# Adaptive-norm modulation columns and the final RMSNorm tail: seeded reductions, work moved between engines, last output tile split in 256-column pieces

A Trainium2 kernel in raw Bass, reviewed for correctness before it was run.

## The reference

~~~python
import jax, jax.numpy as jnp
from jax import lax
import numpy as np
D_MODEL = 1024
BATCH = 1
SEQ = 512
DEPTH = 1
D_MIX = D_MODEL
D_ATTN = D_MIX // 2
D_CONV = D_MIX - D_ATTN
N_HEADS = 8
HEAD_DIM = D_ATTN // N_HEADS
CONV_WIDTH = 3
MOBA_BLOCK = 256
MOBA_TOPK = 3
Q_CHUNK = 64
ROPE_THETA = 10000.0
EPS = 1e-6
NEG = -1e30
kernel_name = "hymba_moba_shortconv_adaln_block"
def rmsnorm(x, g):
    xf = x.astype(jnp.float32)
    y = xf * lax.rsqrt(jnp.mean(xf * xf, axis=-1, keepdims=True) + EPS)
    return (y * g.astype(jnp.float32)).astype(x.dtype)
def rope(t, positions):
    half = HEAD_DIM // 2
    inv_freq = ROPE_THETA ** (-jnp.arange(half, dtype=jnp.float32) / half)
    ang = positions.astype(jnp.float32)[..., None] * inv_freq
    cos = jnp.cos(ang)[:, :, None, :]
    sin = jnp.sin(ang)[:, :, None, :]
    t1 = t[..., :half].astype(jnp.float32)
    t2 = t[..., half:].astype(jnp.float32)
    out = jnp.concatenate([t1 * cos - t2 * sin, t2 * cos + t1 * sin], axis=-1)
    return out.astype(t.dtype)
def moba_attention(q, k, v):
    B, H, S, Dh = q.shape
    nb = -(-S // MOBA_BLOCK)
    s_pad = nb * MOBA_BLOCK
    pad = [(0, 0), (0, 0), (0, s_pad - S), (0, 0)]
    q = jnp.pad(q, pad)
    k = jnp.pad(k, pad)
    v = jnp.pad(v, pad)
    kb = k.reshape(B, H, nb, MOBA_BLOCK, Dh)
    vb = v.reshape(B, H, nb, MOBA_BLOCK, Dh)
    scale = Dh ** -0.5
    n_sel = min(MOBA_TOPK, nb - 1)
    k_mean = jnp.mean(kb.astype(jnp.float32), axis=3)
    n_chunks = s_pad // Q_CHUNK
    q_chunks = q.reshape(B, H, n_chunks, Q_CHUNK, Dh).transpose(2, 0, 1, 3, 4)
    b_ix = jnp.arange(B)[:, None, None]
    h_ix = jnp.arange(H)[None, :, None]
    blk_ids = jnp.arange(nb)
    def chunk(args):
        ci, qc = args
        q_pos = ci * Q_CHUNK + jnp.arange(Q_CHUNK)
        own = (ci * Q_CHUNK) // MOBA_BLOCK
        k_own = lax.dynamic_index_in_dim(kb, own, axis=2, keepdims=False)
        v_own = lax.dynamic_index_in_dim(vb, own, axis=2, keepdims=False)
        k_pos = own * MOBA_BLOCK + jnp.arange(MOBA_BLOCK)
        logit_own = jnp.einsum('bhqd,bhld->bhql', qc, k_own,
                               preferred_element_type=jnp.float32) * scale
        logit_own = jnp.where(k_pos[None, :] <= q_pos[:, None], logit_own, NEG)
        if n_sel == 0:
            p_own = jax.nn.softmax(logit_own, axis=-1).astype(v.dtype)
            return jnp.einsum('bhql,bhld->bhqd', p_own, v_own)
        gate = jnp.einsum('bhqd,bhnd->bhqn', qc.astype(jnp.float32), k_mean)
        gate = jnp.where(blk_ids < own, gate, NEG)
        _, sel = lax.top_k(gate, n_sel)
        valid = sel < own
        sel_flat = sel.reshape(B, H, Q_CHUNK * n_sel)
        k_sel = kb[b_ix, h_ix, sel_flat].reshape(B, H, Q_CHUNK, n_sel, MOBA_BLOCK, Dh)
        v_sel = vb[b_ix, h_ix, sel_flat].reshape(B, H, Q_CHUNK, n_sel, MOBA_BLOCK, Dh)
        logit_past = jnp.einsum('bhqd,bhqnld->bhqnl', qc, k_sel,
                                preferred_element_type=jnp.float32) * scale
        logit_past = jnp.where(valid[..., None], logit_past, NEG)
        logit_past = logit_past.reshape(B, H, Q_CHUNK, n_sel * MOBA_BLOCK)
        logits = jnp.concatenate([logit_past, logit_own], axis=-1)
        p = jax.nn.softmax(logits, axis=-1).astype(v.dtype)
        p_past = p[..., :n_sel * MOBA_BLOCK].reshape(B, H, Q_CHUNK, n_sel, MOBA_BLOCK)
        p_own = p[..., n_sel * MOBA_BLOCK:]
        return (jnp.einsum('bhqnl,bhqnld->bhqd', p_past, v_sel)
                + jnp.einsum('bhql,bhld->bhqd', p_own, v_own))
    out = lax.map(chunk, (jnp.arange(n_chunks), q_chunks))
    out = out.transpose(1, 2, 0, 3, 4).reshape(B, H, s_pad, Dh)
    return out[:, :, :S]
def short_gated_conv(b_gate, c_gate, h, w_conv):
    u = c_gate * h
    y = lax.conv_general_dilated(
        u, w_conv[:, None, :], window_strides=(1,), padding=[(CONV_WIDTH - 1, 0)],
        dimension_numbers=('NWC', 'WIO', 'NWC'), feature_group_count=u.shape[-1])
    return b_gate * y
def setup_inputs(seed: int = 0) -> dict:
    key = jax.random.key(seed)
    ks = jax.random.split(key, 13)
    d_in_cols = 4 * D_ATTN + 4 * D_CONV
    x = jax.random.normal(ks[0], (BATCH, SEQ, D_MODEL), jnp.float32)
    c = jax.random.normal(ks[1], (BATCH, D_MODEL), jnp.float32)
    offsets = jax.random.randint(ks[2], (BATCH, 1), 0, 1024, dtype=jnp.int32)
    positions = jnp.arange(SEQ, dtype=jnp.int32)[None, :] + offsets
    w_ada = jax.random.normal(ks[3], (D_MODEL, 3 * D_MODEL), jnp.float32) * (0.5 * D_MODEL ** -0.5)
    b_ada = 0.01 * jax.random.normal(ks[4], (3 * D_MODEL,), jnp.float32)
    g_norm = 1.0 + 0.02 * jax.random.normal(ks[5], (D_MODEL,), jnp.float32)
    w_in = jax.random.normal(ks[6], (D_MODEL, d_in_cols), jnp.float32) * D_MODEL ** -0.5
    w_conv = jax.random.normal(ks[7], (CONV_WIDTH, D_CONV), jnp.float32) * CONV_WIDTH ** -0.5
    g_attn_out = 1.0 + 0.02 * jax.random.normal(ks[8], (D_ATTN,), jnp.float32)
    g_conv_out = 1.0 + 0.02 * jax.random.normal(ks[9], (D_CONV,), jnp.float32)
    w_out = jax.random.normal(ks[10], (D_MIX, D_MODEL), jnp.float32) * D_MIX ** -0.5
    g_final = 1.0 + 0.02 * jax.random.normal(ks[11], (D_MODEL,), jnp.float32)
    return {"x": x, "c": c, "positions": positions, "w_ada": w_ada, "b_ada": b_ada,
            "g_norm": g_norm, "w_in": w_in, "w_conv": w_conv, "g_attn_out": g_attn_out,
            "g_conv_out": g_conv_out, "w_out": w_out, "g_final": g_final}
def reference(x, c, positions, w_ada, b_ada, g_norm, w_in, w_conv, g_attn_out,
              g_conv_out, w_out, g_final):
    B, S, _ = x.shape
    splits = [D_ATTN, 2 * D_ATTN, 3 * D_ATTN, 4 * D_ATTN,
              4 * D_ATTN + D_CONV, 4 * D_ATTN + 2 * D_CONV, 4 * D_ATTN + 3 * D_CONV]
    for _ in range(DEPTH):
        mod = jax.nn.silu(c) @ w_ada + b_ada
        shift, scale, gate = jnp.split(mod, 3, axis=-1)
        h = rmsnorm(x, g_norm) * (1.0 + scale[:, None, :]) + shift[:, None, :]
        proj = h @ w_in
        q, k, v, z_attn, b_g, c_g, h_c, z_conv = jnp.split(proj, splits, axis=-1)
        q = rope(q.reshape(B, S, N_HEADS, HEAD_DIM), positions).transpose(0, 2, 1, 3)
        k = rope(k.reshape(B, S, N_HEADS, HEAD_DIM), positions).transpose(0, 2, 1, 3)
        v = v.reshape(B, S, N_HEADS, HEAD_DIM).transpose(0, 2, 1, 3)
        y_attn = moba_attention(q, k, v).transpose(0, 2, 1, 3).reshape(B, S, D_ATTN)
        y_attn = rmsnorm(y_attn, g_attn_out) * jax.nn.silu(z_attn)
        y_conv = short_gated_conv(b_g, c_g, h_c, w_conv)
        y_conv = rmsnorm(y_conv, g_conv_out) * jax.nn.silu(z_conv)
        y = jnp.concatenate([y_attn, y_conv], axis=-1) @ w_out
        x = x + gate[:, None, :] * y
    return rmsnorm(x, g_final)
_drawn_inputs = setup_inputs
def setup_inputs(seed=0):
    import zlib
    import numpy as np
    out = dict(_drawn_inputs(seed))
    spreads = {}
    factors = {'b_ada': 6.272, 'g_norm': 7.543, 'g_attn_out': 8.0, 'g_conv_out': 8.0, 'g_final': 2.824}
    for name, (base, spread) in spreads.items():
        noise = np.random.default_rng([zlib.crc32(name.encode()), seed]).standard_normal(out[name].shape)
        drawn = base * np.exp(spread * noise) if base else spread * noise
        out[name] = __import__('jax').numpy.asarray(drawn.astype(out[name].dtype))
    for name, factor in factors.items():
        out[name] = (out[name] * factor).astype(out[name].dtype)
    return out
~~~

## The kernel before

This version passed the check below.

Parts that the change does not touch are left out, as marked.

~~~python
import concourse.bass as bass
from concourse import mybir
from contextlib import ExitStack
F32 = mybir.dt.float32
F32R = mybir.dt.float32r
I32 = mybir.dt.int32
ALU = mybir.AluOpType
ACT = mybir.ActivationFunctionType
P = 128
BANK = 512
HD = 64
TAPS = 3
EPS = 1e-6
MASKED = 1e30
PI = 3.141592653589793
TWO_PI_INV = 1.0 / (2.0 * PI)
ROUND = 1.5 * 2.0 ** 23
PI_BELOW = 3.1415925
C_B, C_GN, C_GA, C_GC, C_WC, C_SIGN, C_INVF, N_PRM = 0, 24, 32, 36, 40, 52, 64, 96
UNITS = ["H0", "B0", "Q1", "K1", "ZC0", "ZA0", "C1", "H1", "B1", "ZC1", "Q2", "K2", "ZA1",
         "C2", "H2", "B2", "Q3", "K3", "ZC2", "C3", "H3", "B3", "ZC3", "ZA2", "ZA3"]
U = {name: n for n, name in enumerate(UNITS)}
NU = len(UNITS)
W_CONV0, W_ATTN0, NSLOT = NU, NU + 4, NU + 8
HEAD_W = 896
# ... lines 26 to 34 left out
def build(nc, x, c, pos, prm_d, ada_d, whead_d, wslots_d, gfin_d, out):
    S, D = x.shape
    KT, TT, NP = D // P, S // P, 4
    assert S == BANK and KT == 8 and TT == 4 and D == 2 * BANK
    NADA = KT + 4
    S_AT = {3: 0, 2: 512, 0: 896, 1: 1024}
    T_AT = {0: 0, 1: 512, 3: 896, 2: 1024}
    S_ORDER = [2, 0, 3, 1]
    TRI = 1280
    SB, TB = [2 * BANK, 5 * BANK], 5 * BANK
    V_BANK = [3, 4, 5, 6]
    PIECES = [(0, 0, 512, 5), (0, 512, 1024, 6), (1, 0, 512, 7), (1, 512, 1024, 4), (2, 0, 512, 1),
              (2, 512, 1024, 0), (3, 0, 512, 2), (3, 512, 768, 3), (3, 768, 1024, 5)]
    gate_d = nc.dram_tensor("gate_row", [P, KT], F32, kind="Internal").ap()
    with ExitStack() as ctx:
        cursor = [(nc.sbuf_base + 31) // 32 * 32]
        def at(name, offset, shape, dt=F32):
            return nc.alloc_sbuf_tensor_at(name, [P, *shape], dt, offset=offset)
        def room(size):
# ... lines 54 to 61 left out
        def sem(name):
            return ctx.enter_context(nc.semaphore(name))
# ... lines 64 to 111 left out
        base = cursor[0]
        gate = sb("gate", [D])
        mod_junk = at("mod_junk", base, [D])
        base = cursor[0]
        gfin = sb("gfin", [D])
        c_bc = at("c_bc", base, [D])
        prm = sb("prm", [N_PRM])
        posi = sb("posi", [TT], I32)
        gs, sh, b1 = sb("gs", [KT]), sb("sh", [KT]), sb("b1", [KT])
        acc = sb("acc", [NADA, 2])
        gcol = sb("gcol", [KT])
        ssx, ssx_e, rstd = sb("ssx", [TT]), sb("ssx_e", [TT]), sb("rstd", [TT])
        nhalf = sb("nhalf", [8])
        rmin, psums, prec = sb("rmin", [8]), sb("psums", [8]), sb("prec", [8])
        ssy, rsy = sb("ssy", [2, TT]), sb("rsy", [2, TT])
        ss2, fin_e, fin = sb("ss2", [16]), sb("fin_e", [TT]), sb("fin", [TT])
        assert cursor[0] <= nc.sbuf_usable_end, (cursor[0], nc.sbuf_usable_end)
        ps = ctx.enter_context(nc.psum_tensor("ps", [P, 8 * BANK], F32))
        def bank(b, lo=0, hi=BANK, p0=0, p1=P):
            return ps[p0:p1, b * BANK + lo:b * BANK + hi]
        c_in, pos_in, prm_in, gfin_in = sem("c_in"), sem("pos_in"), sem("prm_in"), sem("gfin_in")
        x_in = [sem(f"x_in{m}") for m in range(TT)]
# ... lines 134 to 153 left out
        y_tmp, y_attn, za_ok, ya_gated = sem("y_tmp"), sem("y_attn"), sem("za_ok"), sem("ya_gated")
        c_copy, u_ok, tap_ok, y_conv = sem("c_copy"), sem("u_ok"), sem("tap_ok"), sem("y_conv")
        zc_ok, yc_gated = sem("zc_ok"), sem("yc_gated")
        READ_BY = {"C": c_copy, "H": u_ok, "B": y_conv, "ZC": zc_ok, "ZA": za_ok}
        sq_ok = [sem("sqc_ok"), sem("sqa_ok")]
        sq_add = [sem("sqc_add"), sem("sqa_add")]
        ssq_out, ssq_ok, rs_ok, diag_ok, bc_out = (sem("ssq_out"), sem("ssq_ok"), sem("rs_ok"), sem("diag_ok"),
                                                   sem("bc_out"))
        y_norm, y_hi, y_lo = sem("y_norm"), sem("y_hi"), sem("y_lo")
        gcol_ok, gate_out, gate_in = sem("gcol_ok"), sem("gate_out"), sem("gate_in")
        acc_out, om_ok, x2_ok, x2_sq, x2_g = sem("acc_out"), sem("om_ok"), sem("x2_ok"), sem("x2_sq"), sem("x2_g")
        last_sq, x2_left = sem("last_sq"), sem("x2_left")
        fin_sum, fin_rs, fin_left, fin_right = sem("fin_sum"), sem("fin_rs"), sem("fin_left"), sem("fin_right")
        def raw_place(r):
            return raw[r % 3], raw_in[r % 3], 16 * (r // 3 + 1)
        def slot_place(n):
            if n >= W_ATTN0:
                return wa_hi[:, n - W_ATTN0, :], wa_lo[:, n - W_ATTN0, :]
            i = (n + 4) % 6
            return w_hi[i][:, :], w_lo[i][:, :]
        def emptied(n):
# ... lines 175 to 188 left out
        def _(sp):
            def load_raw(r, src, wide):
                dst, arrived, _ = raw_place(r)
                if 3 <= r < KT + 3:
                    sp.wait_ge(hw_lo, r - 2)
                elif r >= KT + 3:
                    sp.wait_ge(s_lo, r - KT - 2)
                sp.dma_start(dst[:, 0:wide], src).then_inc(arrived, 16)
            def load_ada(j):
                dst, arrived, _ = ada_place(j)
                if j >= 4:
                    sp.wait_ge(mod_step, 2 * ((j - 4 if j < 10 else j - 2) + 1))
                sp.dma_start(dst[:, :, :], ada_d[j]).then_inc(arrived, 16)
            sp.dma_start(crow[0:1, :], c).then_inc(c_in, 16)
            sp.dma_start(posi[:, :], pos).then_inc(pos_in, 16)
            sp.dma_start(prm[:, :], prm_d).then_inc(prm_in, 16)
            for m in range(TT):
                sp.dma_start(xt[:, m, :], x[m * P:(m + 1) * P, :]).then_inc(x_in[m], 16)
            for two in range(2):
                sp.dma_start(ada[0][:, two, :], ada_d[0, :, two, :]).then_inc(a0_in[two], 16)
            for j in range(KT):
                load_raw(j, whead_d[j], HEAD_W)
                if j + 1 < KT:
                    load_ada(j + 1)
            def heads_together(dst, src, done):
                for of, to in ((0, 0), (32, 64), (64, 32), (96, 96)):
                    sp.dma_start(dst[to:to + 32, :, :].bitcast(F32), src[of:of + 32, :, :].bitcast(F32)).then_inc(done, 16)
            def regroup_q(p):
                sp.wait_ge(q_split, p + 1)
# ... lines 218 to 225 left out
            for n in range(NSLOT):
                load_raw(KT + n, wslots_d[n], D)
                if n in (5, 10, 16, 21):
                    regroup_q((5, 10, 16, 21).index(n))
                if n in (5, 10, 17, 22):
                    regroup_k((5, 10, 17, 22).index(n))
                if n in (2, 3, 14, 15):
                    load_ada({2: 8, 3: 9, 14: 10, 15: 11}[n])
                if n == 20:
                    sp.wait_ge(gcol_ok, 1)
                    sp.dma_start(gate_d, gcol[:, :]).then_inc(gate_out, 16)
                if n == NU - 1:
                    sp.wait_ge(gate_out, 16)
                    sp.dma_start(gate[:, :], gate_d.rearrange("p k -> (p k)").partition_broadcast(P)).then_inc(gate_in, 16)
                    sp.wait_ge(mod_step, 2 * NADA)
                    sp.dma_start(gfin[:, :], gfin_d.partition_broadcast(P)).then_inc(gfin_in, 16)
            sp.wait_ge(scores, 3 * 2 * NP)
            for m in range(TT):
                sp.dma_start(x2[:, m, :], x[m * P:(m + 1) * P, :]).then_inc(x2_in[m], 16)
            for m in range(TT - 1):
                sp.wait_ge(fin_left, m + 1)
                sp.wait_ge(fin_right, m + 1)
                sp.dma_start(out[m * P:(m + 1) * P, :], x2[:, m, :]).then_inc(out_done, 16)
            m = TT - 1
            sp.wait_ge(fin_right, m + 1)
            sp.dma_start(out[m * P:(m + 1) * P, BANK:], x2[:, m, BANK:]).then_inc(out_done, 16)
            sp.wait_ge(out_done, 16 * TT)
            sp.wait_ge(out_left, 16)
        @block.scalar
        def _(act):
            act.wait_ge(c_in, 16)
            nc.scalar.activation(crow[0:1, :], crow[0:1, :], ACT.Silu).then_inc(c_silu, 1)
            def square_x(m):
                act.wait_ge(x_in[m], 16)
                if m:
                    act.wait_ge(x_sq, m)
                nc.scalar.activation(x_junk[:, :], xt[:, m, :], ACT.Square, scale=D ** -0.5,
                                     accum_out=ssx[:, m:m + 1]).then_inc(x_sq, 1)
            def head_w(j):
                src, arrived, count = raw_place(j)
                act.wait_ge(arrived, count)
                if j >= 4:
                    act.wait_ge(chunk_done, j - 3)
                nc.scalar.activation(w_hi[j % 4][:, 0:HEAD_W], src[:, 0:HEAD_W], ACT.Copy).then_inc(hw_hi, 1)
            def slot(n):
                src, arrived, count = raw_place(KT + n)
# ... lines 272 to 278 left out
                elif n >= 6:
                    act.wait_ge(unit_out, n - 5)
                nc.scalar.activation(slot_place(n)[0], src[:, :], ACT.Copy).then_inc(s_hi, 1)
            square_x(0)
            square_x(1)
            square_x(2)
            act.wait_ge(angle, angle_steps)
            for src, dst in ((ang, sin_k), (turns, cos_k)):
                nc.scalar.activation(dst[:, :, :].rearrange("p m (r f) -> p m r f", r=4),
                                     src[:, :, :].unsqueeze(2).broadcast_to([P, TT, 4, 32]), ACT.Sin).then_inc(trig_k, 1)
            square_x(3)
            act.wait_ge(x_rstd, TT)
            nc.scalar.activation(xt[:, TT - 1, :], xt[:, TT - 1, :], ACT.Copy, scale=rstd[:, TT - 1:TT]).then_inc(x_norm3, 1)
            act.wait_ge(trig_tr, 1)
            nc.scalar.activation(sin_t[:, :], bank(2), ACT.Copy, scale=prm[:, C_SIGN:C_SIGN + 1]).then_inc(trig_ok, 1)
            for j in range(KT):
                if j:
                    head_w(j)
                act.wait_ge(mod_ok, 2 * j + 2)
                act.wait_ge(x_tr, j + 1)
                if j >= 2:
                    act.wait_ge(hlo_ok, j - 1)
                nc.scalar.activation(h_hi[:, j], bank(0), ACT.Identity, scale=gs[:, j:j + 1],
                                     bias=sh[:, j:j + 1]).then_inc(hhi_ok, 1)
                if j == 0:
                    nc.scalar.activation(cos_t[:, :], bank(3), ACT.Copy).then_inc(trig_ok, 1)
                nc.scalar.activation(h32[:, j % 2], bank(0), ACT.Identity, scale=gs[:, j:j + 1],
                                     bias=sh[:, j:j + 1]).then_inc(h_ok, 1)
                if j >= KT - 2:
                    slot(j - (KT - 2))
            def q_high(p):
                act.wait_ge(rope_r, 2 * p + 1)
                act.wait_ge(dup_q, 64 * p)
                nc.scalar.activation(qt[:, 0], rq[:, :], ACT.Copy, scale=-(HD ** -0.5)).then_inc(q_split, 1)
            def k_high(p):
                act.wait_ge(rope_r, 2 * p + 2)
                act.wait_ge(dup_k, 64 * p)
                nc.scalar.activation(kt[:, 0], rk[:, :], ACT.Copy).then_inc(k_split, 1)
            def value_high(m):
                act.wait_ge(head_out, 3 + m)
                nc.scalar.activation(v2[:, m, :, 0:HD], bank(V_BANK[m]).rearrange("p (h d) -> p h d", d=HD),
                                     ACT.Copy).then_inc(v_hi, 1)
            def copy_c(p):
                if p == 0:
                    act.wait_ge(head_out, 7)
                else:
                    act.wait_ge(unit_out, U[f"C{p}"] + 1)
                    act.wait_ge(u_ok, p)
                nc.scalar.activation(cz[:, :], bank(7 if p == 0 else U[f"C{p}"] % 2), ACT.Copy).then_inc(c_copy, 1)
            def silu(name):
                n, p = U[name], int(name[2])
                to, ok, used = (zc, zc_ok, yc_gated) if name[1] == "C" else (za, za_ok, ya_gated)
                act.wait_ge(unit_out, n + 1)
                act.wait_ge(used, p)
                nc.scalar.activation(to[:, :], bank(n % 2), ACT.Silu).then_inc(ok, 1)
            def exponents(p, h):
                for n, i in enumerate(S_ORDER):
# ... lines 336 to 338 left out
                    nc.scalar.activation(probs[h][:, a:a + w], probs[h][:, a:a + w], ACT.Exp, scale=-1.0,
                                         bias=rmin[:, e:e + 1], accum_out=psums[:, e:e + 1]).then_inc(exps, 1)
            def probs_high(p, h):
                act.wait_ge(p_tr, 2 * p + h + 1)
                act.wait_ge(pv_out, 2 * p + h)
                nc.scalar.activation(pt_hi[:, :], ps[:, TB:TB + TRI], ACT.Copy).then_inc(p_hi, 1)
            def other_half(p, h):
                act.wait_ge(pv_out, 2 * p + h + 1)
                act.wait_ge(y_attn, 2 * p)
                src = bank(2, p0=64, p1=128) if h == 0 else bank(3, p0=0, p1=64)
                nc.scalar.activation(ytmp[64 * h:64 * h + 64, :], src, ACT.Copy).then_inc(y_tmp, 1)
            def square_y(g, p):
                if g == 0:
# ... lines 352 to 356 left out
                if p >= 2:
                    act.wait_ge(sq_add[g], p - 1)
                nc.scalar.activation(sqsum[:, g] if p == 0 else sq[:, g], src, ACT.Square).then_inc(sq_ok[g], 1)
            def y_high(g):
                for p in range(NP):
                    act.wait_ge(y_norm, NP * g + p + 1)
                    nc.scalar.activation(group(g)[1][:, p], group(g)[0][:, p], ACT.Copy).then_inc(y_hi, 1)
            def y_diag(g):
                act.wait_ge(rs_ok, g + 1)
# ... lines 366 to 459 left out
            def square_out(e):
                m, lo, hi, _ = PIECES[e]
                act.wait_ge(x2_ok, e + 1)
                if e:
                    act.wait_ge(x2_sq, e)
                nc.scalar.activation(sq_junk[:, 0:hi - lo], x2[:, m, lo:hi], ACT.Square, scale=D ** -0.5,
                                     accum_out=ss2[:, e:e + 1]).then_inc(x2_sq, 1)
            def scale_left(m):
                act.wait_ge(fin_rs, m + 1)
                if m < TT - 1:
                    act.wait_ge(x2_g, m + 1)
                else:
                    act.wait_ge(x2_left, 1)
                nc.scalar.activation(x2[:, m, 0:BANK], x2[:, m, 0:BANK], ACT.Copy,
                                     scale=fin[:, m:m + 1]).then_inc(fin_left, 1)
            for e in range(len(PIECES) - 1):
                square_out(e)
                if e in (3, 5, 7):
                    scale_left((e - 3) // 2)
            scale_left(TT - 1)
            m = TT - 1
            act.wait_ge(fin_left, TT)
            nc.scalar.dma_start(out[m * P:(m + 1) * P, 0:BANK], x2[:, m, 0:BANK]).then_inc(out_left, 16)
        @block.gpsimd
        def _(pool):
            nc.gpsimd.memset(ident[:, :], 0.0).then_inc(pool_step, 1)
            nc.gpsimd.memset(mask[:, :], 0.0).then_inc(pool_step, 1)
            nc.gpsimd.memset(nhalf[:, :], -0.5).then_inc(pool_step, 1)
            pool.wait_ge(pool_step, 1)
            nc.gpsimd.affine_select(out=ident[:, :], in_=ident[:, :], compare_op=ALU.not_equal, fill=1.0, base=0,
                                    pattern=[[-1, P]], channel_multiplier=1).then_inc(ident_ok, 1)
            pool.wait_ge(pool_step, 3)
            nc.gpsimd.affine_select(out=mask[:, S - P:S], in_=mask[:, S - P:S], compare_op=ALU.is_ge, fill=MASKED,
                                    base=0, pattern=[[-1, P]], channel_multiplier=1).then_inc(mask_ok, 1)
            for m in range(TT):
                pool.wait_ge(x_sq, m + 1)
                nc.gpsimd.tensor_scalar(ssx_e[:, m:m + 1], ssx[:, m:m + 1], EPS, None, ALU.add).then_inc(pool_step, 1)
                pool.wait_ge(pool_step, 4 + m)
                nc.gpsimd.tensor_tensor(rstd[:, m:m + 1], ssx_e[:, m:m + 1], nhalf[:, 0:1], ALU.pow
                                        ).then_inc(x_rstd, 1)
            def slot(n):
                src = raw_place(KT + n)[0]
                hi, lo = slot_place(n)
                pool.wait_ge(s_hi, n + 1)
                nc.gpsimd.tensor_tensor(lo, src[:, :], hi.bitcast(F32), ALU.subtract).then_inc(s_lo, 1)
            def add_square(g, p):
                pool.wait_ge(sq_ok[g], p + 1)
                if p >= 2:
                    pool.wait_ge(sq_add[g], p - 1)
                nc.gpsimd.tensor_tensor(sqsum[:, g], sqsum[:, g], sq[:, g], ALU.add).then_inc(sq_add[g], 1)
            def y_rstd(g):
                pool.wait_ge(ssq_ok, g + 1)
                nc.gpsimd.tensor_tensor(rsy[:, g, :], ssy[:, g, :], nhalf[:, 0:TT], ALU.pow).then_inc(rs_ok, 1)
            def y_low(g):
                for p in range(NP):
                    pool.wait_ge(y_hi, NP * g + p + 1)
                    raw_y, hi, lo = group(g)
                    nc.gpsimd.tensor_tensor(lo[:, p], raw_y[:, p], hi[:, p].bitcast(F32), ALU.subtract
                                            ).then_inc(y_lo, 1)
            pool.wait_ge(mod_step, 2 * KT)
            for n in range(12):
                slot(n)
            add_square(0, 1)
            slot(12)
            slot(13)
            slot(14)
            slot(15)
            add_square(1, 1)
            slot(16)
# ... lines 529 to 550 left out
            for m in range(TT):
                if m < TT - 1:
                    pool.wait_ge(x2_sq, 2 * m + 1)
                    if m == 0:
                        pool.wait_ge(gfin_in, 16)
                    nc.gpsimd.tensor_tensor(x2[:, m, 0:BANK], x2[:, m, 0:BANK], gfin[:, 0:BANK], ALU.mult
                                            ).then_inc(x2_g, 1)
                pool.wait_ge(fin_sum, m + 1)
                nc.gpsimd.tensor_tensor(fin[:, m:m + 1], fin_e[:, m:m + 1], nhalf[:, 0:1], ALU.pow
                                        ).then_inc(fin_rs, 1)
        @block.vector
        def _(dve):
            nc.vector.memset(ones[:, :], 1.0).then_inc(ones_ok, 1)
            nc.vector.memset(u[:, 0:TAPS - 1], 0.0).then_inc(u0_ok, 1)
            steps = [0]
            def step(ins):
                ins.then_inc(angle, 1)
                steps[0] += 1
                dve.wait_ge(angle, steps[0])
            dve.wait_ge(pos_in, 16)
            dve.wait_ge(prm_in, 16)
            nc.vector.tensor_scalar(b1[:, :], prm[:, C_B + KT:C_B + 2 * KT], 1.0, None, ALU.add).then_inc(b1_ok, 1)
            nc.vector.tensor_copy(posf[:, :], posi[:, :]).then_inc(b1_ok, 1)
            dve.wait_ge(b1_ok, 2)
            for m in range(TT):
                ins = nc.vector.tensor_scalar(ang[:, m, :], prm[:, C_INVF:C_INVF + 32], posf[:, m:m + 1], None, ALU.mult)
            step(ins)
            step(nc.vector.tensor_scalar(turns[:, :, :], ang[:, :, :], TWO_PI_INV, ROUND, ALU.mult, ALU.add))
            step(nc.vector.tensor_scalar(turns[:, :, :], turns[:, :, :], ROUND, None, ALU.subtract))
            for piece in pieces:
                step(nc.vector.scalar_tensor_tensor(out=ang[:, :, :], in0=turns[:, :, :], scalar=-piece,
                                                    in1=ang[:, :, :], op0=ALU.mult, op1=ALU.add))
            step(nc.vector.tensor_scalar(ang[:, :, :], ang[:, :, :], PI_BELOW, -PI_BELOW, ALU.min, ALU.max))
            step(nc.vector.scalar_tensor_tensor(out=turns[:, :, :], in0=ang[:, :, :], scalar=-1.0,
                                                in1=ang[:, :, :], op0=ALU.mult, op1=ALU.min))
            nc.vector.tensor_scalar(turns[:, :, :], turns[:, :, :], PI / 2, None, ALU.add).then_inc(angle, 1)
            def mod_half(j, two):
                if j == 0:
                    src = ada[0]
                    dve.wait_ge(a0_in[two], 16)
                else:
                    src, arrived, count = ada_place(j)
                    dve.wait_ge(arrived, count)
                if j == 0:
                    dve.wait_ge(cb_out, 2)
                if j == 1 and two == 0:
                    dve.wait_ge(cb_ok, 2)
                if j or two:
                    dve.wait_ge(mod_step, 2 * j + two)
                c_rows = c_bc[:, :] if j else ps[:, 4 * BANK:6 * BANK]
                dve.tensor_tensor_reduce(mod_junk[:, :], src[:, two, :], c_rows, 1.0, 0.0, ALU.mult, ALU.add,
                                         acc[:, j, two:two + 1]).then_inc(mod_step, 1)
            def mod_column(j, two):
                dve.wait_ge(mod_step, 2 * j + two + 1)
                if two == 0:
                    nc.vector.tensor_scalar(gs[:, j:j + 1], acc[:, j, 0:1], b1[:, j:j + 1],
                                            prm[:, C_GN + j:C_GN + j + 1], ALU.add, ALU.mult).then_inc(mod_ok, 1)
                else:
                    nc.vector.tensor_scalar(sh[:, j:j + 1], acc[:, j, 1:2], prm[:, C_B + j:C_B + j + 1], None,
                                            ALU.add).then_inc(mod_ok, 1)
            def scale_x(m):
                dve.wait_ge(x_rstd, m + 1)
                nc.vector.tensor_scalar(xt[:, m, :], xt[:, m, :], rstd[:, m:m + 1], None, ALU.mult).then_inc(x_norm, 1)
            scale_x(0)
            scale_x(1)
            scale_x(2)
            mod_half(0, 0)
            mod_column(0, 0)
            mod_half(0, 1)
            mod_column(0, 1)
            src, arrived, count = raw_place(0)
            dve.wait_ge(arrived, count)
            nc.vector.tensor_copy(w_hi[0][:, 0:HEAD_W], src[:, 0:HEAD_W]).then_inc(hw_hi0, 1)
            for i in range(2):
                nc.vector.tensor_copy(c_bc[:, i * BANK:(i + 1) * BANK], bank(4 + i)).then_inc(cb_ok, 1)
            for j in range(KT):
                if j:
                    for two in range(2):
                        mod_half(j, two)
                    for two in range(2):
                        mod_column(j, two)
                dve.wait_ge(hw_hi if j else hw_hi0, j if j else 1)
                nc.vector.tensor_tensor(w_lo[j % 4][:, 0:HEAD_W], raw_place(j)[0][:, 0:HEAD_W],
                                        w_hi[j % 4][:, 0:HEAD_W].bitcast(F32), ALU.subtract).then_inc(hw_lo, 1)
                dve.wait_ge(hhi_ok, j + 1)
                dve.wait_ge(h_ok, j + 1)
                nc.vector.tensor_tensor(h_lo[:, j], h32[:, j % 2], h_hi[:, j].bitcast(F32), ALU.subtract
                                        ).then_inc(hlo_ok, 1)
            def rope(name):
                p, k = int(name[1]), name[0] == "K"
# ... lines 641 to 655 left out
                nc.vector.tensor_tensor(m2[0:64, :], bank(b, p0=64, p1=128), sin_t[64:128, :], ALU.mult)
                nc.vector.tensor_tensor(m2[64:128, :], bank(b, p0=0, p1=64), sin_t[0:64, :], ALU.mult).then_inc(rope_m, 1)
                dve.wait_ge(rope_m, count + 1)
                nc.vector.tensor_tensor(to[:, :], m1[:, :], m2[:, :], ALU.add).then_inc(rope_r, 1)
            def q_low(p):
                dve.wait_ge(q_split, p + 1)
# ... lines 662 to 675 left out
            def conv_taps(p):
                dve.wait_ge(c_copy, p + 1)
                dve.wait_ge(unit_out, U[f"H{p}"] + 1)
                if p == 0:
                    dve.wait_ge(u0_ok, 1)
                nc.vector.tensor_tensor(u[:, TAPS - 1:], cz[:, :], bank(U[f"H{p}"] % 2), ALU.mult).then_inc(u_ok, 1)
                dve.wait_ge(u_ok, p + 1)
                if p:
# ... lines 684 to 693 left out
            def conv_out(p):
                dve.wait_ge(tap_ok, 3 * p + 3)
                dve.wait_ge(unit_out, U[f"B{p}"] + 1)
                nc.vector.tensor_tensor(yc[:, :], yc[:, :], bank(U[f"B{p}"] % 2), ALU.mult).then_inc(y_conv, 1)
            def conv_gated(p):
                dve.wait_ge(zc_ok, p + 1)
                dve.wait_ge(y_conv, p + 1)
                nc.vector.scalar_tensor_tensor(out=yc_raw[:, p], in0=yc[:, :], scalar=prm[:, C_GC + p:C_GC + p + 1],
                                               in1=zc[:, :], op0=ALU.mult, op1=ALU.mult).then_inc(yc_gated, 1)
            def least(p, h):
                if p == 0 and h == 0:
# ... lines 705 to 707 left out
                for n, i in enumerate(S_ORDER):
# ... lines 709 to 712 left out
                    dve.tensor_tensor_reduce(probs[h][:, a:a + w], mask[:, S - w:S], ps[:, SB[h] + a:SB[h] + a + w], 1.0,
                                             3.0e38, ALU.add, ALU.min, rmin[:, e:e + 1]).then_inc(row_min, 1)
            def normalise(p, h):
                dve.wait_ge(exps, 8 * p + 4 * h + 4)
# ... lines 717 to 728 left out
            def join_halves(p, h):
                dve.wait_ge(y_tmp, 2 * p + h + 1)
                a, b = 64 * h, 64 * h + 64
                nc.vector.tensor_tensor(ya_raw[a:b, p], ytmp[a:b, :], bank(2 + h, p0=a, p1=b), ALU.add).then_inc(y_attn, 1)
            def attn_gated(p):
                dve.wait_ge(za_ok, p + 1)
                dve.wait_ge(sq_ok[1], p + 1)
                dve.wait_ge(y_attn, 2 * p + 2)
                nc.vector.scalar_tensor_tensor(out=ya_raw[:, p], in0=ya_raw[:, p], scalar=prm[:, C_GA + p:C_GA + p + 1],
                                               in1=za[:, :], op0=ALU.mult, op1=ALU.mult).then_inc(ya_gated, 1)
            def y_sums(g):
                dve.wait_ge(ssq_out, g + 1)
# ... lines 741 to 743 left out
            def y_scaled(g, p):
                dve.wait_ge(bc_out, g + 1)
                dve.wait_ge((yc_gated, ya_gated)[g], p + 1)
                y = group(g)[0][:, p]
                nc.vector.tensor_tensor(y, y, bank((4, 3)[g]), ALU.mult).then_inc(y_norm, 1)
            rope("Q0")
            rope("K0")
# ... lines 751 to 787 left out
            rope("K2")
            join_halves(1, 0)
            probs_low(1, 1)
            k_low(2)
            mod_half(10, 1)
            join_halves(1, 1)
            mod_half(11, 0)
            attn_gated(1)
            mod_half(11, 1)
            dve.wait_ge(mod_step, 2 * NADA)
            nc.vector.tensor_tensor(gcol[:, :], acc[:, KT:, :].rearrange("p a b -> p (a b)"),
                                    prm[:, C_B + 2 * KT:C_B + 3 * KT], ALU.add).then_inc(gcol_ok, 1)
            least(2, 0)
            least(2, 1)
            conv_taps(2)
            normalise(2, 0)
            conv_out(2)
            normalise(2, 1)
            rope("Q3")
            q_low(3)
            probs_low(2, 0)
# ... lines 809 to 833 left out
            def residual(e):
                m, lo, hi, b = PIECES[e]
                dve.wait_ge(acc_out, e + 1)
                if e == 0:
                    dve.wait_ge(gate_in, 16)
                if e < 2 * TT and e % 2 == 0:
                    dve.wait_ge(x2_in[m], 16)
                if e >= 2:
                    dve.wait_ge(x2_ok, e - 1)
                o = om[:, e % 2, 0:hi - lo]
                nc.vector.tensor_tensor(o, bank(b, 0, hi - lo), gate[:, lo:hi], ALU.mult).then_inc(om_ok, 1)
                dve.wait_ge(om_ok, e + 1)
                nc.vector.tensor_tensor(x2[:, m, lo:hi], x2[:, m, lo:hi], o, ALU.add).then_inc(x2_ok, 1)
            def sum_out(m):
                e = 2 * m
                dve.wait_ge(x2_sq, e + 2)
                src = ss2[:, e + 1:e + 2]
                if m == TT - 1:
                    dve.wait_ge(last_sq, 1)
                    dve.wait_ge(gcol_ok, 2)
                    nc.vector.tensor_scalar(fin_e[:, m:m + 1], ss2[:, e + 2:e + 3], ss2[:, 12:13], EPS,
                                            ALU.add, ALU.add).then_inc(fin_sum, 1)
                else:
                    nc.vector.tensor_scalar(fin_e[:, m:m + 1], ss2[:, e:e + 1], ss2[:, e + 1:e + 2], EPS,
                                            ALU.add, ALU.add).then_inc(fin_sum, 1)
            def scale_right(m):
                dve.wait_ge(fin_rs, m + 1)
                if m == 0:
                    dve.wait_ge(gfin_in, 16)
                nc.vector.scalar_tensor_tensor(out=x2[:, m, BANK:], in0=x2[:, m, BANK:], scalar=fin[:, m:m + 1],
                                               in1=gfin[:, BANK:], op0=ALU.mult, op1=ALU.mult).then_inc(fin_right, 1)
            for e in range(len(PIECES)):
                if e == 8:
                    dve.wait_ge(x2_sq, 8)
                    nc.vector.tensor_scalar(ss2[:, 12:13], ss2[:, 6:7], ss2[:, 7:8], None, ALU.add).then_inc(gcol_ok, 1)
                residual(e)
                if e in (2, 4, 6):
                    sum_out((e - 2) // 2)
                if e in (3, 5, 7):
                    scale_right((e - 3) // 2)
                if e == 7:
                    dve.wait_ge(x2_sq, 7)
                    nc.vector.tensor_tensor(x2[:, 3, 0:BANK], x2[:, 3, 0:BANK], gfin[:, 0:BANK], ALU.mult
                                            ).then_inc(x2_left, 1)
            m, lo, hi, _ = PIECES[-1]
            dve.wait_ge(x2_ok, len(PIECES))
            dve.tensor_tensor_reduce(om[:, 1, 0:hi - lo], x2[:, m, lo:hi], x2[:, m, lo:hi], 1.0 / D, 0.0, ALU.mult, ALU.add,
                                     ss2[:, 8:9]).then_inc(last_sq, 1)
            sum_out(TT - 1)
            scale_right(TT - 1)
        @block.tensor
        def _(pe):
            def mm3(o, a_hi, a_lo, b_hi, b_lo, start, stop):
                nc.tensor.matmul(o, a_hi, b_lo, start=start, stop=False)
                nc.tensor.matmul(o, a_lo, b_hi, start=False, stop=False)
                return nc.tensor.matmul(o, a_hi, b_hi, start=False, stop=stop)
            pe.wait_ge(ones_ok, 1)
            pe.wait_ge(c_silu, 1)
            for i in range(2):
                nc.tensor.matmul(bank(4 + i), ones[0:1, :], crow[0:1, i * BANK:(i + 1) * BANK], start=True, stop=True
                                 ).then_inc(cb_out, 1)
            pe.wait_ge(ident_ok, 1)
            pe.wait_ge(mask_ok, 1)
            def keep_warm(w):
                nc.tensor.matmul(bank(7, 0, w), ident[:, :], mask[:, 0:w], start=True, stop=True)
            keep_warm(BANK)
            pe.wait_ge(trig_k, 2)
            for b, src in ((2, sin_k), (3, cos_k)):
                for m in range(TT):
                    ins = nc.tensor.transpose(bank(b, m * P, (m + 1) * P), src[:, m, :], ident[:, :])
            ins.then_inc(trig_tr, 1)
            def x_tile(j):
                if j:
                    pe.wait_ge(h_ok, j)
                for m in range(TT):
                    if j == 0:
                        if m < TT - 1:
                            pe.wait_ge(x_norm, m + 1)
                        else:
                            keep_warm(2 * P)
                            keep_warm(2 * P)
                            pe.wait_ge(x_norm3, 1)
                    ins = nc.tensor.transpose(bank(0, m * P, (m + 1) * P), xt[:, m, j * P:(j + 1) * P], ident[:, :])
                ins.then_inc(x_tr, 1)
            def head_operands(j):
                i = j % 4
                for b, col in ((1, 0), (2, P)):
                    cols = slice(col, col + P)
                    yield bank(b), w_hi[i][:, cols], w_lo[i][:, cols], h_hi[:, j], h_lo[:, j], True
# ... lines 923 to 928 left out
            def head_chunk(j):
                pe.wait_ge(hw_hi if j else hw_hi0, j if j else 1)
                pe.wait_ge(hhi_ok, j + 1)
                operands = list(head_operands(j))
# ... lines 933 to 942 left out
                if j == KT - 1:
                    pe.wait_ge(hlo_ok, j + 1)
                    for o, a_hi, a_lo, b_hi, b_lo, _ in head_operands(j):
                        nc.tensor.matmul(o, a_hi, b_lo, start=False, stop=False)
# ... lines 947 to 949 left out
                for o, a_hi, a_lo, b_hi, b_lo, channel_rows in head_operands(j):
                    if channel_rows:
                        nc.tensor.matmul(o, a_lo, b_hi, start=False, stop=False)
                    else:
                        nc.tensor.matmul(o, a_hi, b_lo, start=False, stop=False)
                pe.wait_ge(hlo_ok, j + 1)
                for o, a_hi, a_lo, b_hi, b_lo, channel_rows in head_operands(j):
                    if channel_rows:
# ... lines 958 to 1123 left out
_INS = ["x", "c", "positions", "w_ada", "b_ada", "g_norm", "w_in", "w_conv", "g_attn_out", "g_conv_out",
        "w_out", "g_final"]
def host_layout(v):
    import numpy as np
    D, A = 1024, 512
# ... lines 1129 to 1162 left out
def kernel(**inputs):
# ... lines 1164 to 1169 left out
    for name, a in given:
        a = np.ascontiguousarray(a)
        arrays[f"in_{name}"] = a
        args.append(nc.dram_tensor(f"in_{name}", a.shape, mybir.dt.from_np(a.dtype), kind="ExternalInput").ap())
    args.append(nc.dram_tensor("out_0", inputs["x"].shape[1:], F32, kind="ExternalOutput").ap())
# ... lines 1175 to 1178 left out
~~~

## The change

The change shortens the serial chains at the head and tail of the kernel. Bias additions are folded into the reductions as their starting values, so `sh` and `gcol` come straight out of `tensor_tensor_reduce`. The scale column `gs` becomes one ScalarE affine over a precomputed `b1 = (b + 1) * g_norm`. At the end, the partial sum plus EPS seeds the last square-sum, which writes `fin_e` directly, and the last row tile is scaled and stored in 256-column pieces so that stores overlap scaling.

~~~diff
--- before.py
+++ after.py
@@ -117,9 +117,9 @@
         c_bc = at("c_bc", base, [D])
         prm = sb("prm", [N_PRM])
         posi = sb("posi", [TT], I32)
         gs, sh, b1 = sb("gs", [KT]), sb("sh", [KT]), sb("b1", [KT])
-        acc = sb("acc", [NADA, 2])
+        acc = sb("acc", [KT])
         gcol = sb("gcol", [KT])
         ssx, ssx_e, rstd = sb("ssx", [TT]), sb("ssx_e", [TT]), sb("rstd", [TT])
         nhalf = sb("nhalf", [8])
         rmin, psums, prec = sb("rmin", [8]), sb("psums", [8]), sb("prec", [8])
@@ -159,11 +159,11 @@
         sq_add = [sem("sqc_add"), sem("sqa_add")]
         ssq_out, ssq_ok, rs_ok, diag_ok, bc_out = (sem("ssq_out"), sem("ssq_ok"), sem("rs_ok"), sem("diag_ok"),
                                                    sem("bc_out"))
         y_norm, y_hi, y_lo = sem("y_norm"), sem("y_hi"), sem("y_lo")
-        gcol_ok, gate_out, gate_in = sem("gcol_ok"), sem("gate_out"), sem("gate_in")
+        gate_out, gate_in = sem("gate_out"), sem("gate_in")
         acc_out, om_ok, x2_ok, x2_sq, x2_g = sem("acc_out"), sem("om_ok"), sem("x2_ok"), sem("x2_sq"), sem("x2_g")
-        last_sq, x2_left = sem("last_sq"), sem("x2_left")
+        part_ok, x2_left = sem("part_ok"), sem("x2_left")
         fin_sum, fin_rs, fin_left, fin_right = sem("fin_sum"), sem("fin_rs"), sem("fin_left"), sem("fin_right")
         def raw_place(r):
             return raw[r % 3], raw_in[r % 3], 16 * (r // 3 + 1)
         def slot_place(n):
@@ -231,9 +231,9 @@
                     regroup_k((5, 10, 17, 22).index(n))
                 if n in (2, 3, 14, 15):
                     load_ada({2: 8, 3: 9, 14: 10, 15: 11}[n])
                 if n == 20:
-                    sp.wait_ge(gcol_ok, 1)
+                    sp.wait_ge(mod_step, 2 * NADA)
                     sp.dma_start(gate_d, gcol[:, :]).then_inc(gate_out, 16)
                 if n == NU - 1:
                     sp.wait_ge(gate_out, 16)
                     sp.dma_start(gate[:, :], gate_d.rearrange("p k -> (p k)").partition_broadcast(P)).then_inc(gate_in, 16)
@@ -246,12 +246,13 @@
                 sp.wait_ge(fin_left, m + 1)
                 sp.wait_ge(fin_right, m + 1)
                 sp.dma_start(out[m * P:(m + 1) * P, :], x2[:, m, :]).then_inc(out_done, 16)
             m = TT - 1
-            sp.wait_ge(fin_right, m + 1)
-            sp.dma_start(out[m * P:(m + 1) * P, BANK:], x2[:, m, BANK:]).then_inc(out_done, 16)
-            sp.wait_ge(out_done, 16 * TT)
-            sp.wait_ge(out_left, 16)
+            for i, lo in enumerate((BANK, BANK + 2 * P)):
+                sp.wait_ge(fin_right, TT + i)
+                sp.dma_start(out[m * P:(m + 1) * P, lo:lo + 2 * P], x2[:, m, lo:lo + 2 * P]).then_inc(out_done, 16)
+            sp.wait_ge(out_done, 16 * (TT + 1))
+            sp.wait_ge(out_left, 32)
         @block.scalar
         def _(act):
             act.wait_ge(c_in, 16)
             nc.scalar.activation(crow[0:1, :], crow[0:1, :], ACT.Silu).then_inc(c_silu, 1)
@@ -293,9 +294,13 @@
             nc.scalar.activation(sin_t[:, :], bank(2), ACT.Copy, scale=prm[:, C_SIGN:C_SIGN + 1]).then_inc(trig_ok, 1)
             for j in range(KT):
                 if j:
                     head_w(j)
-                act.wait_ge(mod_ok, 2 * j + 2)
+                act.wait_ge(mod_step, 2 * j + 1)
+                nc.scalar.activation(gs[:, j:j + 1], acc[:, j:j + 1], ACT.Identity, scale=prm[:, C_GN + j:C_GN + j + 1],
+                                     bias=b1[:, j:j + 1]).then_inc(mod_ok, 1)
+                act.wait_ge(mod_ok, j + 1)
+                act.wait_ge(mod_step, 2 * j + 2)
                 act.wait_ge(x_tr, j + 1)
                 if j >= 2:
                     act.wait_ge(hlo_ok, j - 1)
                 nc.scalar.activation(h_hi[:, j], bank(0), ACT.Identity, scale=gs[:, j:j + 1],
@@ -465,22 +470,24 @@
                 nc.scalar.activation(sq_junk[:, 0:hi - lo], x2[:, m, lo:hi], ACT.Square, scale=D ** -0.5,
                                      accum_out=ss2[:, e:e + 1]).then_inc(x2_sq, 1)
             def scale_left(m):
                 act.wait_ge(fin_rs, m + 1)
-                if m < TT - 1:
-                    act.wait_ge(x2_g, m + 1)
-                else:
-                    act.wait_ge(x2_left, 1)
+                act.wait_ge(x2_g, m + 1)
                 nc.scalar.activation(x2[:, m, 0:BANK], x2[:, m, 0:BANK], ACT.Copy,
                                      scale=fin[:, m:m + 1]).then_inc(fin_left, 1)
             for e in range(len(PIECES) - 1):
                 square_out(e)
                 if e in (3, 5, 7):
                     scale_left((e - 3) // 2)
-            scale_left(TT - 1)
             m = TT - 1
-            act.wait_ge(fin_left, TT)
-            nc.scalar.dma_start(out[m * P:(m + 1) * P, 0:BANK], x2[:, m, 0:BANK]).then_inc(out_left, 16)
+            act.wait_ge(fin_rs, m + 1)
+            act.wait_ge(x2_left, 1)
+            for lo in (0, 2 * P):
+                nc.scalar.activation(x2[:, m, lo:lo + 2 * P], x2[:, m, lo:lo + 2 * P], ACT.Copy, scale=fin[:, m:m + 1]
+                                     ).then_inc(fin_left, 1)
+            for i, lo in enumerate((0, 2 * P)):
+                act.wait_ge(fin_left, TT + i)
+                nc.scalar.dma_start(out[m * P:(m + 1) * P, lo:lo + 2 * P], x2[:, m, lo:lo + 2 * P]).then_inc(out_left, 16)
         @block.gpsimd
         def _(pool):
             nc.gpsimd.memset(ident[:, :], 0.0).then_inc(pool_step, 1)
             nc.gpsimd.memset(mask[:, :], 0.0).then_inc(pool_step, 1)
@@ -515,9 +522,9 @@
                     pool.wait_ge(y_hi, NP * g + p + 1)
                     raw_y, hi, lo = group(g)
                     nc.gpsimd.tensor_tensor(lo[:, p], raw_y[:, p], hi[:, p].bitcast(F32), ALU.subtract
                                             ).then_inc(y_lo, 1)
-            pool.wait_ge(mod_step, 2 * KT)
+            pool.wait_ge(hlo_ok, KT)
             for n in range(12):
                 slot(n)
             add_square(0, 1)
             slot(12)
@@ -568,9 +575,10 @@
                 steps[0] += 1
                 dve.wait_ge(angle, steps[0])
             dve.wait_ge(pos_in, 16)
             dve.wait_ge(prm_in, 16)
-            nc.vector.tensor_scalar(b1[:, :], prm[:, C_B + KT:C_B + 2 * KT], 1.0, None, ALU.add).then_inc(b1_ok, 1)
+            nc.vector.scalar_tensor_tensor(out=b1[:, :], in0=prm[:, C_B + KT:C_B + 2 * KT], scalar=1.0,
+                                           in1=prm[:, C_GN:C_GN + KT], op0=ALU.add, op1=ALU.mult).then_inc(b1_ok, 1)
             nc.vector.tensor_copy(posf[:, :], posi[:, :]).then_inc(b1_ok, 1)
             dve.wait_ge(b1_ok, 2)
             for m in range(TT):
                 ins = nc.vector.tensor_scalar(ang[:, m, :], prm[:, C_INVF:C_INVF + 32], posf[:, m:m + 1], None, ALU.mult)
@@ -597,28 +605,25 @@
                     dve.wait_ge(cb_ok, 2)
                 if j or two:
                     dve.wait_ge(mod_step, 2 * j + two)
                 c_rows = c_bc[:, :] if j else ps[:, 4 * BANK:6 * BANK]
-                dve.tensor_tensor_reduce(mod_junk[:, :], src[:, two, :], c_rows, 1.0, 0.0, ALU.mult, ALU.add,
-                                         acc[:, j, two:two + 1]).then_inc(mod_step, 1)
-            def mod_column(j, two):
-                dve.wait_ge(mod_step, 2 * j + two + 1)
-                if two == 0:
-                    nc.vector.tensor_scalar(gs[:, j:j + 1], acc[:, j, 0:1], b1[:, j:j + 1],
-                                            prm[:, C_GN + j:C_GN + j + 1], ALU.add, ALU.mult).then_inc(mod_ok, 1)
+                if j < KT and two == 0:
+                    to, first = acc[:, j:j + 1], 0.0
+                elif j < KT:
+                    to, first = sh[:, j:j + 1], prm[:, C_B + j:C_B + j + 1]
                 else:
-                    nc.vector.tensor_scalar(sh[:, j:j + 1], acc[:, j, 1:2], prm[:, C_B + j:C_B + j + 1], None,
-                                            ALU.add).then_inc(mod_ok, 1)
+                    at = 2 * (j - KT) + two
+                    to, first = gcol[:, at:at + 1], prm[:, C_B + 2 * KT + at:C_B + 2 * KT + at + 1]
+                dve.tensor_tensor_reduce(mod_junk[:, :], src[:, two, :], c_rows, 1.0, first, ALU.mult, ALU.add,
+                                         to).then_inc(mod_step, 1)
             def scale_x(m):
                 dve.wait_ge(x_rstd, m + 1)
                 nc.vector.tensor_scalar(xt[:, m, :], xt[:, m, :], rstd[:, m:m + 1], None, ALU.mult).then_inc(x_norm, 1)
             scale_x(0)
             scale_x(1)
             scale_x(2)
             mod_half(0, 0)
-            mod_column(0, 0)
             mod_half(0, 1)
-            mod_column(0, 1)
             src, arrived, count = raw_place(0)
             dve.wait_ge(arrived, count)
             nc.vector.tensor_copy(w_hi[0][:, 0:HEAD_W], src[:, 0:HEAD_W]).then_inc(hw_hi0, 1)
             for i in range(2):
@@ -626,10 +631,8 @@
             for j in range(KT):
                 if j:
                     for two in range(2):
                         mod_half(j, two)
-                    for two in range(2):
-                        mod_column(j, two)
                 dve.wait_ge(hw_hi if j else hw_hi0, j if j else 1)
                 nc.vector.tensor_tensor(w_lo[j % 4][:, 0:HEAD_W], raw_place(j)[0][:, 0:HEAD_W],
                                         w_hi[j % 4][:, 0:HEAD_W].bitcast(F32), ALU.subtract).then_inc(hw_lo, 1)
                 dve.wait_ge(hhi_ok, j + 1)
@@ -793,11 +796,8 @@
             join_halves(1, 1)
             mod_half(11, 0)
             attn_gated(1)
             mod_half(11, 1)
-            dve.wait_ge(mod_step, 2 * NADA)
-            nc.vector.tensor_tensor(gcol[:, :], acc[:, KT:, :].rearrange("p a b -> p (a b)"),
-                                    prm[:, C_B + 2 * KT:C_B + 3 * KT], ALU.add).then_inc(gcol_ok, 1)
             least(2, 0)
             least(2, 1)
             conv_taps(2)
             normalise(2, 0)
@@ -846,17 +846,10 @@
                 nc.vector.tensor_tensor(x2[:, m, lo:hi], x2[:, m, lo:hi], o, ALU.add).then_inc(x2_ok, 1)
             def sum_out(m):
                 e = 2 * m
                 dve.wait_ge(x2_sq, e + 2)
-                src = ss2[:, e + 1:e + 2]
-                if m == TT - 1:
-                    dve.wait_ge(last_sq, 1)
-                    dve.wait_ge(gcol_ok, 2)
-                    nc.vector.tensor_scalar(fin_e[:, m:m + 1], ss2[:, e + 2:e + 3], ss2[:, 12:13], EPS,
-                                            ALU.add, ALU.add).then_inc(fin_sum, 1)
-                else:
-                    nc.vector.tensor_scalar(fin_e[:, m:m + 1], ss2[:, e:e + 1], ss2[:, e + 1:e + 2], EPS,
-                                            ALU.add, ALU.add).then_inc(fin_sum, 1)
+                nc.vector.tensor_scalar(fin_e[:, m:m + 1], ss2[:, e:e + 1], ss2[:, e + 1:e + 2], EPS,
+                                        ALU.add, ALU.add).then_inc(fin_sum, 1)
             def scale_right(m):
                 dve.wait_ge(fin_rs, m + 1)
                 if m == 0:
                     dve.wait_ge(gfin_in, 16)
@@ -864,9 +857,9 @@
                                                in1=gfin[:, BANK:], op0=ALU.mult, op1=ALU.mult).then_inc(fin_right, 1)
             for e in range(len(PIECES)):
                 if e == 8:
                     dve.wait_ge(x2_sq, 8)
-                    nc.vector.tensor_scalar(ss2[:, 12:13], ss2[:, 6:7], ss2[:, 7:8], None, ALU.add).then_inc(gcol_ok, 1)
+                    nc.vector.tensor_scalar(ss2[:, 12:13], ss2[:, 6:7], ss2[:, 7:8], EPS, ALU.add, ALU.add).then_inc(part_ok, 1)
                 residual(e)
                 if e in (2, 4, 6):
                     sum_out((e - 2) // 2)
                 if e in (3, 5, 7):
@@ -875,13 +868,16 @@
                     dve.wait_ge(x2_sq, 7)
                     nc.vector.tensor_tensor(x2[:, 3, 0:BANK], x2[:, 3, 0:BANK], gfin[:, 0:BANK], ALU.mult
                                             ).then_inc(x2_left, 1)
             m, lo, hi, _ = PIECES[-1]
+            dve.wait_ge(part_ok, 1)
             dve.wait_ge(x2_ok, len(PIECES))
-            dve.tensor_tensor_reduce(om[:, 1, 0:hi - lo], x2[:, m, lo:hi], x2[:, m, lo:hi], 1.0 / D, 0.0, ALU.mult, ALU.add,
-                                     ss2[:, 8:9]).then_inc(last_sq, 1)
-            sum_out(TT - 1)
-            scale_right(TT - 1)
+            dve.tensor_tensor_reduce(om[:, 1, 0:hi - lo], x2[:, m, lo:hi], x2[:, m, lo:hi], 1.0 / D, ss2[:, 12:13], ALU.mult,
+                                     ALU.add, fin_e[:, m:m + 1]).then_inc(fin_sum, 1)
+            dve.wait_ge(fin_rs, TT)
+            for lo in (BANK, BANK + 2 * P):
+                nc.vector.scalar_tensor_tensor(out=x2[:, m, lo:lo + 2 * P], in0=x2[:, m, lo:lo + 2 * P], scalar=fin[:, m:m + 1],
+                                               in1=gfin[:, lo:lo + 2 * P], op0=ALU.mult, op1=ALU.mult).then_inc(fin_right, 1)
         @block.tensor
         def _(pe):
             def mm3(o, a_hi, a_lo, b_hi, b_lo, start, stop):
                 nc.tensor.matmul(o, a_hi, b_lo, start=start, stop=False)
@@ -909,9 +905,8 @@
                     if j == 0:
                         if m < TT - 1:
                             pe.wait_ge(x_norm, m + 1)
                         else:
-                            keep_warm(2 * P)
                             keep_warm(2 * P)
                             pe.wait_ge(x_norm3, 1)
                     ins = nc.tensor.transpose(bank(0, m * P, (m + 1) * P), xt[:, m, j * P:(j + 1) * P], ident[:, :])
                 ins.then_inc(x_tr, 1)
~~~

## The check

The check is the build for the chip, then a run in the instruction-level simulator with its race detector on. The run must end, and the outputs must be finite and agree with the reference within bounds. The ways it can end:

A. it passes
B. a data race: two accesses to the same memory (SBUF, PSUM or DRAM) that nothing orders, a PSUM bank conflict among them
C. a semaphore race: a wait that different increments can meet, or an increment or clear that is not ordered with a wait and can change what the wait sees
D. deadlock or hang: instructions wait on each other for ever, whether the build finds the cycle, the simulator stops, or the run times out
E. NaN or inf turns up in an output or on the way
F. wrong values: finite, but they differ from the reference by more than the check allows
G. a read of memory that was never written or still holds another tile's data, or an access out of bounds
H. the build refuses the kernel: no space, an operand or instruction that the hardware rules do not allow, or a check of the builder such as low-precision accumulation
I. the chip stops the program with an error

## The review, before the run

**Seeded reductions.** This place deserves the least trust. `tensor_tensor_reduce` took only immediates as its fifth value before (`0.0`, `3.0e38`). It now takes `[P, 1]` operands: `prm[:, C_B + j:...]`, the gate bias column and `ss2[:, 12:13]`, next to an immediate scale. The Trainium skill's page on DVE scalar operands allows fp32 pointer scalars, and `tensor_scalar` here already mixes a pointer with EPS. No visible line proves that this builder accepts a pointer seed. If it does, the seed adds to the scaled sum, which is what the code needs.

**Algebra.**
- The old `gs` was `(acc + b + 1) * gn`. The new one is `acc * gn + (b + 1) * gn`, which is equal.
- `gcol` index `2 * (j - KT) + two` matches the old flattening of `acc[:, KT:, :]`, with biases at columns 16 to 23.
- `fin_e` for the last tile is `ss2[6] + ss2[7] + EPS + sum(x²)/D`, with EPS counted once.
- The local `at` in `mod_half` hides the allocator only inside that function.

**`acc`, `gs`, `sh`, `b1`.**
- VectorE writes `acc[:, j]` as increment 2j+1 of `mod_step`, and ScalarE waits `2 * j + 1`.
- `sh[:, j]` is increment 2j+2, waited before `h_hi`.
- Each `mod_half` after the first waits for the previous one, so the counts identify the instruction.
- `gs` is written and read on ScalarE with `act.wait_ge(mod_ok, j + 1)` between. ScalarE is now the only visible incrementer of `mod_ok`, giving 8 in all.
- `b1` and `prm` reach ScalarE through `b1_ok` and `prm_in`, which VectorE waits for before the first `mod_half`.

**Removed VectorE waits.** `mod_column` used to wait on `mod_step`. VectorE still waits `hhi_ok, j + 1` in each trip, and that implies `mod_step >= 2j+2`. PE's first writes over banks 4 and 5 also follow `hhi_ok`, so the modulation reads of those banks are complete.

**Gate row.** SP waits `mod_step, 2 * NADA` = 24 before it stores `gcol`, and 12 × 2 reductions give 24. The load of `gate` over `mod_junk` comes later in the same queue. `gfin` over `c_bc` keeps its own wait. VectorE first writes `om` after `gate_in`, which carries the 24 along.

**Pool start.** `hlo_ok, KT` is stronger than the old wait. The eighth `h_lo` needs ScalarE's trip 7, including `slot(0)` before it. Raw loads 8 and 9 need only `hw_lo` 6 and 7; `s_lo` first matters at load 11. No cycle back to Pool exists.

**Tail counts.**
- `fin_sum`: three `sum_out` calls plus the last reduction, 4. Pool waits 1 to 4.
- `fin_right`: 3 + 2 = 5. SP waits 4, then 5.
- `fin_left`: 3 + 2 = 5. ScalarE waits 4, then 5, before its two stores.
- `out_done`: 3 + 2 stores, 80, equal to `16 * (TT + 1)`. `out_left`: 32.
- `x2_g` is waited only for tiles 0 to 2, which are the ones Pool produces. Tile 3 uses `x2_left`.

**Tail hazards.**
- `ss2[:, 12]` is ordered by `part_ok`.
- `om[:, 1]` was last read for piece 7, covered by `x2_ok` 9.
- ScalarE's square of piece 7 is covered by `x2_sq` 8 before VectorE overwrites those columns.
- VectorE's own read of piece 8 is closed by `fin_sum`, then `fin_rs`.
- The stores read columns disjoint from those still being scaled, and write disjoint columns of `out`.

**Other.** `acc` shrinks, so space is no worse. Dropping one `keep_warm` removes a matmul with no increment. The only visible uses of `gcol_ok` and `last_sq` are gone. Changed rounding is of fp32 order, and the moved Identity adds no wide-range function.

Chances: A 0.78, B 0.04, C 0.02, D 0.03, E 0.01, F 0.03, G 0.01, H 0.07, I 0.01.

Forecast: A

## The result

The version passed the check. It also gave the right result on a Trainium2 chip.

## Which parts matter

Each of these was run through the same check:

- the change without its part at lines 469 to 519 (from `if m < TT - 1:`) of the kernel before: deadlocked ("DeadlockException: Deadlock detected! / simulate(): machine quiescent with 5 timeline(s) still parked — deadlock: /   core 0 I-3132: parked on SemWait { wait: SyncWait { sync_type: semaphore, id: 122, ant_name: Some("out_left"), wait_mode: sem_ge_imm, wait_value: Some(32), wait_reg: None }, receive_overhead_ns: 0 }")

## Why

The check settles that the version passes. Of the separate orderings, one run tests only the ScalarE tail and Pool's changed start; the rest below is read from the code.

**Seeded reductions.** `tensor_tensor_reduce` now takes `[P, 1]` operands where it took `0.0`. The build accepted them, and the outputs agreed. For `sh` and `gcol` the product scale is 1.0, so the order of scaling and seeding does not matter. In the last one it does: the scale is `1.0 / D` and the seed `ss2[:, 12:13]` already holds `ss2[6] + ss2[7] + EPS`, the mean-square share of 768 of 1024 columns. Were the seed scaled too, roughly a quarter of the mean square would remain, and the last 128 rows would come out about twice too large (not run).

**The seed's own ordering.** VectorE writes `ss2[:, 12:13]` and later reads it as a scalar operand. `dve.wait_ge(part_ok, 1)` stands between. The Trainium skill's VectorE page reports that the chip can read such a `[P, 1]` value stale in the next operation of the same engine without a semaphore, and that one operation in between removed it. Here `residual(8)` puts two operations between, so whether dropping this wait would fail is open (not run).

**`gs` moved to ScalarE.** VectorE's write of `acc[:, j]` is `mod_step` increment 2j+1, and ScalarE waits `act.wait_ge(mod_step, 2 * j + 1)`. ScalarE then writes `gs[:, j]` and uses it as `scale`, with `act.wait_ge(mod_ok, j + 1)` between. `sh[:, j]` is increment 2j+2, which `act.wait_ge(mod_step, 2 * j + 2)` covers. Each `mod_half` after the first waits for its predecessor, so a count names one instruction. The formula holds because `b1` is now `(b + 1) * g_norm`; leaving the old `b1` would have given wrong scales (not run).

**Gate row.** Twelve chunks with two halves give 24, and SP waits `2 * NADA` = 24 before it stores `gcol`. The last increment comes where the old `gcol_ok` increment came just after, so SP is not held longer than before. A wait of 22 would not itself have covered chunk 11 (not run).

**Tail counts.** `fin_right` gets 3 + 2 = 5, and SP waits 4, then 5. `fin_left` gets 3 + 2 = 5, and ScalarE waits 4, then 5. `out_done` gets five stores, 80, equal to `16 * (TT + 1)`. `out_left` gets two stores, 32.

**The run with a part left out.** It restores lines 469 to 519: the old ScalarE tail and the old Pool start. ScalarE's program then ends with one store and 16 on `out_left`. SP's program ends with `sp.wait_ge(out_done, 16 * (TT + 1))` and then `sp.wait_ge(out_left, 32)`. SP is parked at that last line, and no later instruction can raise the semaphore; the message names `out_left` and value 32. To arrive there SP had to pass the wait for 80, so all five of its own stores finished with Pool's old wait. This shows that the value 32 needs the split of ScalarE's store. It also shows that `pool.wait_ge(hlo_ok, KT)` is not needed for progress.

**Pool's new start.** The eighth `h_lo` depends on ScalarE's work through its trip 7, including `slot(0)` in trip 6, whose raw load needs only `hw_lo` 6. Nothing on that path visibly waits for Pool's `s_lo`, whose first visible use is at load 11. The full version's pass agrees.

**Not settled.** The run stopped before it could compare values, so whether Pool's old wait would also give a clean, right result is open. The message does not name the other four parked timelines. No run tests the removed `keep_warm`, the dropped `mod_column` waits or the moved EPS one by one.

## On a chip

The simulator pass alone leaves open how the real engines treat a value passed on within one engine; the skill's VectorE page measures stale reads there between consecutive operations without a semaphore, and the code has `mod_ok` and `part_ok` waits at two places where the changed code does this. The result above reports right values on a Trainium2 chip; how many runs were made is not shown.

## The review in hindsight

The forecast was right. The step that the left-out run bears on was counting each tail semaphore against its waits: "`out_done`: 3 + 2 stores, 80, equal to `16 * (TT + 1)`. `out_left`: 32." The run with the ScalarE tail left out confirms that this is one place where the change has to agree with itself across two engines.

The seeded reduction, named as deserving the least trust, was a fair choice: no visible line showed that the builder takes a pointer there, and the build settled it. The review also said that an accepted seed adds to the scaled sum, which the tail needs; no visible line showed that either, and the right outputs bear it out.

The Pool argument, that `hlo_ok, KT` is stronger and makes no cycle, holds up. No real flaw stands out.

## What to carry to other kernels

When a final store is split in pieces, recount the completion semaphore on both sides: here one engine's two stores and another engine's wait for 32 had to change together, and the run with only one side changed deadlocked. When a bias or partial sum becomes the seed of a reduction, check whether the reduction's scale also touches it, and that a semaphore orders the seed's write before its use as a scalar operand, on the same engine too. When a step moves to another engine, count which increment stands for which column.
